# A change to a kernel

A Trainium2 kernel in Tile. Each change is traced through the code before it is run; then its result is given, and at the end why.

## The inputs

From the reference program:

~~~python
D_MODEL = 2048
BATCH = 1
SEQ = 256
DEPTH = 2
HEAD_DIM = 128
ROPE_THETA = 10000.0
NORM_EPS = 1e-6
Q_BLOCK = 128
GATHER_Q_BLOCK = 64
MLA_HEADS = 8
MLA_Q_RANK = 512
MLA_KV_RANK = 256
MLA_NOPE = 128
MLA_ROPE = 64
MLA_V = 128
DSA_HEADS = 8
IDX_HEADS = 16
IDX_DIM = 64
DSA_TOPK_MAX = 256
MOBA_HEADS = 8
MOBA_BLOCK = 256
MOBA_TOPK = 3
MOBA_Q_BLOCK = 32
DIL_HEADS = 8
DIL_PATTERNS = ((128, 1), (512, 4), (2048, 16))
D_FF = 4 * D_MODEL
EVEN_SPLITS = (MLA_Q_RANK, MLA_KV_RANK, MLA_ROPE, DSA_HEADS * HEAD_DIM, DSA_HEADS * HEAD_DIM, DSA_HEADS * HEAD_DIM, IDX_HEADS * IDX_DIM, IDX_DIM, IDX_HEADS)
EVEN_IN = sum(EVEN_SPLITS)
EVEN_OUT = MLA_HEADS * MLA_V + DSA_HEADS * HEAD_DIM
ODD_SPLITS = (MOBA_HEADS * HEAD_DIM,) * 3 + (DIL_HEADS * HEAD_DIM,) * 3
ODD_IN = sum(ODD_SPLITS)
ODD_OUT = (MOBA_HEADS + DIL_HEADS) * HEAD_DIM
N_EVEN = (DEPTH + 1) // 2
N_ODD = DEPTH // 2
kernel_name = 'hybrid_mla_dsa_moba_dilated'
_drawn_inputs = setup_inputs
def setup_inputs(seed: int = 0) -> dict:
    key = jax.random.key(seed)
    ks = jax.random.split(key, 14)
    def nrm(k, shape, fan_in):
        return jax.random.normal(k, shape, jnp.float32) * fan_in ** -0.5
    def gain(k, shape):
        return 1.0 + 0.02 * jax.random.normal(k, shape, jnp.float32)
    return {
        'x': jax.random.normal(ks[0], (BATCH, SEQ, D_MODEL), jnp.float32),
        'ln_mix': gain(ks[1], (DEPTH, D_MODEL)),
        'ln_mlp': gain(ks[2], (DEPTH, D_MODEL)),
        'ln_final': gain(ks[3], (D_MODEL,)),
        'e_w_in': nrm(ks[4], (N_EVEN, D_MODEL, EVEN_IN), D_MODEL),
        'e_g_q': gain(ks[5], (N_EVEN, MLA_Q_RANK)),
        'e_g_kv': gain(ks[6], (N_EVEN, MLA_KV_RANK)),
        'e_w_uq': nrm(ks[7], (N_EVEN, MLA_Q_RANK, MLA_HEADS * (MLA_NOPE + MLA_ROPE)), MLA_Q_RANK),
        'e_w_ukv': nrm(ks[8], (N_EVEN, MLA_KV_RANK, MLA_HEADS * (MLA_NOPE + MLA_V)), MLA_KV_RANK),
        'e_w_out': nrm(ks[9], (N_EVEN, EVEN_OUT, D_MODEL), EVEN_OUT),
        'o_w_in': nrm(ks[10], (N_ODD, D_MODEL, ODD_IN), D_MODEL),
        'o_w_out': nrm(ks[11], (N_ODD, ODD_OUT, D_MODEL), ODD_OUT),
        'mlp_w1': nrm(ks[12], (DEPTH, D_MODEL, D_FF), D_MODEL),
        'mlp_w2': nrm(ks[13], (DEPTH, D_FF, D_MODEL), D_FF),
    }
def setup_inputs(seed=0):
    import zlib
    import numpy as np
    out = dict(_drawn_inputs(seed))
    spreads = {}
    factors = {'ln_final': 25.655,
     'e_g_q': 8.0,
     'e_g_kv': 8.0,
     'ln_mlp': 8.0,
     'o_w_in': 8.0,
     'o_w_out': 8.0}
    for name, (base, spread) in spreads.items():
        noise = np.random.default_rng([zlib.crc32(name.encode()), seed]).standard_normal(out[name].shape)
        drawn = base * np.exp(spread * noise) if base else spread * noise
        out[name] = jnp.asarray(drawn.astype(out[name].dtype))
    for name, factor in factors.items():
        out[name] = (out[name] * factor).astype(out[name].dtype)
    return out
~~~

## The kernel

This version passes the check below. Parts that the changes do not touch are left out, as marked.

~~~python
# ... lines 1 to 7 stand in the diff
from concourse import mybir
from concourse._compat import with_exitstack
F32 = mybir.dt.float32
F32R = mybir.dt.float32r
I32 = mybir.dt.int32
AF = mybir.ActivationFunctionType
ALU = mybir.AluOpType
AX = mybir.AxisListType
PSUM = bass.MemoryType.PSUM
P = 128
S = 256
D = 2048
NT = S // P
KT = D // P
FF = 4 * D
HD = 128
NEG = -1.0e30
# ... lines 25 to 30 left out
KEYS = P + S
NG = 4 * KT + 6
CONSTS = (("ident", 128), ("cosT", S), ("sinT", S), ("cc64", 128), ("ss64", 128), ("causal", KEYS), ("dil", KEYS))
def shape_constants():
# ... lines 35 to 41 left out
    causal = np.where(k <= q, 0.0, NEG)
    n = np.zeros((S, S))
    for window, dil in ((128, 1), (512, 4), (2048, 16)):
        n += ((q - k) >= 0) & ((q - k) <= window) & ((q - k) % dil == 0)
    dilated = np.where(n > 0, np.log(np.maximum(n, 1.0)) / SC128, NEG)
    both = lambda a: np.concatenate([a[:P, :P], a[P:]], 1)
    c128, s128 = rope(128)
    c64, s64 = rope(64)
    rows = lambda a, b: np.concatenate([np.concatenate([a[:P], b[:P]], 1), np.concatenate([a[P:], b[P:]], 1)], 1)
    parts = [np.eye(P), np.concatenate([c128, c128], 1).T, np.concatenate([s128, -s128], 1).T, rows(c64, c64), rows(-s64, s64),
             both(causal), both(dilated)]
    return np.concatenate([a.astype(np.float32) for a in parts], 1)
@with_exitstack
def decoder_trunk(ctx, tc, const, x_in, ln_mix, ln_mlp, ln_final, e_w_in, e_g_q, e_g_kv, e_w_uq, e_w_ukv, e_w_out,
                  o_w_in, o_w_out, mlp_w1, mlp_w2, out):
    nc = tc.nc
    cpool = ctx.enter_context(tc.tile_pool(name="cpool", bufs=1))
    wpool = ctx.enter_context(tc.tile_pool(name="wpool", bufs=1))
    small = ctx.enter_context(tc.tile_pool(name="small", bufs=1))
    acc = ctx.enter_context(tc.tile_pool(name="acc", bufs=4, space=PSUM))
    ptr = ctx.enter_context(tc.tile_pool(name="ptr", bufs=2, space=PSUM))
    psc = ctx.enter_context(tc.tile_pool(name="psc", bufs=2, space=PSUM))
    uid = [0]
# ... lines 65 to 76 stand in the diff
    gains = cpool.tile([P, NG], F32, name="gains")
    xv = x_in[0].rearrange("(t p) d -> p t d", p=P)
    def load_x(a, b):
        nc.sync.dma_start(x[:, :, a:b], xv[:, :, a:b])
    load_x(0, 256)
    nc.sync.dma_start(ident, const[:, :P])
    warm = small.tile([P, 1], F32, name="warm")
    nc.vector.memset(warm, 0.0)
    nc.scalar.activation(warm, warm, AF.Exp)
    pend = deque()
    def tick(rate=1):
        for _ in range(min(rate, len(pend))):
            pend.popleft()()
    def idle(n):
        pend.extend([lambda: None] * n)
    def flush():
        tick(len(pend))
    slots = {"T4": 5, "v4": 2, "tk": 3}
    def take(pool, tag, shape, bufs, dt=F32):
        while slots[tag] == 0:
            pend.popleft()()
        slots[tag] -= 1
# ... lines 99 to 149 stand in the diff
        def rows(self, k0, n):
            ah, al = self.act
            wh, wl = self.w.get(k0, n)
            for kk in range(n):
                k = k0 + kk
# ... lines 155 to 184 stand in the diff
        v = small.tile([P, n], F32, name=nm("v"), tag="rs_v", bufs=2)
        nc.vector.tensor_scalar(v, ss, 1.0 / mean_over, EPS, op0=ALU.mult, op1=ALU.add)
        inverse_root(y, v, n)
    def inverse_root(y, v, n):
        b = small.tile([P, n], I32, name=nm("b"), tag="rs_b", bufs=2)
        t = small.tile([P, n], F32, name=nm("t"), tag="rs_t", bufs=2)
        nc.vector.tensor_scalar(b, v.bitcast(I32), 1, None, op0=ALU.logical_shift_right)
        nc.vector.tensor_scalar(y.bitcast(I32), b, -1.0, 1597463007.0, op0=ALU.mult, op1=ALU.add)
        for _ in range(3):
            nc.vector.scalar_tensor_tensor(t, y, -0.5, y, op0=ALU.mult, op1=ALU.mult)
            nc.vector.tensor_mul(t, t, v)
            nc.vector.scalar_tensor_tensor(y, t, 1.5, y, op0=ALU.add, op1=ALU.mult)
    def sumsq(dst, src):
        junk = wpool.tile([P, 512], F32, name=nm("junk"), tag="junk", bufs=1)
        nc.scalar.activation(junk[:, : src.shape[-1]], src, AF.Square, accum_out=dst)
    def scaled_transpose(src, gain, dst_h, dst_l):
        def part(k0):
            pt = ptr.tile([P, 2, S], F32, name=nm("pt"), tag="pt")
            for j in range(2):
                for t in range(NT):
                    transposed(pt[:, j, t * P : t * P + P], src(t, k0 + j))
            for j in range(2):
                k = k0 + j
                nc.scalar.activation(dst_h[:, k, :], pt[:, j, :], AF.Copy, scale=gain[:, k : k + 1])
                nc.vector.scalar_tensor_tensor(dst_l[:, k, :], pt[:, j, :], gain[:, k : k + 1], dst_h[:, k, :].bitcast(F32),
                                               op0=ALU.mult, op1=ALU.subtract)
        return [partial(part, k0) for k0 in range(0, dst_h.shape[1], 2)]
    def norm_block(i, n, ss, late=False):
# ... lines 213 to 217 left out
        parts = scaled_transpose(lambda t, k: x[:, t, n * 512 + k * P : n * 512 + (k + 1) * P],
                                gains[:, i * KT + 4 * n : i * KT + 4 * n + 4], xh[:, 4 * n : 4 * n + 4, :], xl[:, 4 * n : 4 * n + 4, :])
        return parts + [square] if late else parts
    def new_ss(n=4):
        return small.tile([P, NT, n], F32, name=nm("ss"))
    def finish_norm(ss):
        tot = small.tile([P, NT], F32, name=nm("tot"), tag="tot", bufs=2)
        r = small.tile([P, NT], F32, name=nm("r"))
        nc.vector.tensor_reduce(tot, ss, axis=AX.X, op=ALU.add)
        rsqrt(r, tot, NT, D)
        return r
    def rope(dst, src, nh, hd, t, r):
# ... lines 230 to 237 stand in the diff
        nc.vector.scalar_tensor_tensor(b[:, :, :h], v[:, :, h:], r, bc(ss[:, :h]), op0=ALU.mult, op1=ALU.mult)
        nc.vector.scalar_tensor_tensor(b[:, :, h:], v[:, :, :h], r, bc(ss[:, h:]), op0=ALU.mult, op1=ALU.mult)
        nc.vector.tensor_add(dst.rearrange("p (n d) -> p n d", d=hd), a, b)
    def rope_tables(pool, r):
        tab = pool.tile([P, 2, S], F32, name=nm("tab"))
        pend.append(partial(fill_tables, tab, r))
        return tab
    def fill_tables(tab, r):
        ones = wpool.tile([P, P], F32, name=nm("ones"), tag="junk", bufs=1)
# ... lines 247 to 253 stand in the diff
        nc.vector.tensor_mul(tab[:, 1, :], pd[:, :S], C["sinT"])
    def heads(pool, src, tab, rate=1):
        o = [bank((P, 2, S)) for _ in range(2)]
        w = Weights([src], KT)
        for i in range(KT // 2):
            wh, wl = w.get(2 * i, 2)
            for f in range(4):
                fs = slice(f * P, f * P + P)
                for kk in range(2):
                    k = 2 * i + kk
                    mm(o[f // 2][:, f % 2, :], (wh[:, kk, fs], wl[:, kk, fs]), (xh[:, k, :], xl[:, k, :]),
                       k == 0 and f % 2 == 0, k == KT - 1, skip_group_check=True)
            tick(rate)
# ... lines 267 to 274 stand in the diff
            nc.vector.tensor_mul(b[H:], o[j][:H], two(tab[:H, 1, :]))
            nc.vector.tensor_add(dst[:, 2 * j : 2 * j + 2, :], a, b)
        return dst
    def attend(pool, scores, bias, scale, values, oh, ol, o0, done):
        pr, po = {}, {}
        def weigh(h):
            ps = psc.tile([P, 512], F32, name=nm("ps"), tag="ps")
            mx = small.tile([P, 2], F32, name=nm("mx"), tag="mx", bufs=4)
            sm = pool.tile([P, KEYS], F32, name=nm("sm"), tag="sm", bufs=3)
            su = small.tile([P, 2], F32, name=nm("su"), tag="su", bufs=4)
            for t, (a, n) in enumerate(SPAN):
                scores(h, ps[:, a : a + n], t)
            for t, (a, n) in enumerate(SPAN):
# ... lines 288 to 304 left out
        def mix(h):
# ... lines 306 to 309 left out
            if h % 2:
                hi, lo = oh[:, o0 + h - 1 : o0 + h + 1, :], ol[:, o0 + h - 1 : o0 + h + 1, :]
# ... lines 312 to 315 left out
        def part(i):
            if 0 <= i - 3 < 4:
                mix(i - 3)
            if 0 <= i - 2 < 4:
                turn(i - 2)
            if i < 4:
                weigh(i)
        return [partial(part, i) for i in range(7)]
    def plain_transpose(tok, dst, done=None):
        def part(k0):
            n = min(2, nk - k0)
            pt = ptr.tile([P, 2, S], F32, name=nm("pt"), tag="pt")
            for j in range(n):
                for t in range(NT):
                    transposed(pt[:, j, t * P : t * P + P], tok[t][:, (k0 + j) * P : (k0 + j + 1) * P])
            dst(k0, n, pt[:, :n, :])
            if done and k0 + n == nk:
                done()
        nk = tok[0].shape[1] // P
# ... lines 335 to 337 left out
        nc.vector.tensor_tensor(lo, src, hi.bitcast(F32), op=ALU.subtract)
    def rotated(pool, o, hd, r, width=512):
# ... lines 340 to 345 left out
    def split_rows(pool, o, hd, r):
        tok = rotated(pool, o, hd, r)
        hi, lo = (take(pool, "T4", [P, 4, S], 5, F32R) for _ in range(2))
# ... lines 349 to 360 left out
        def f(h, o, t):
            nc.tensor.matmul(o, q[:, h, t * P : t * P + P], k[:, h, : SPAN[t][1]], start=True, stop=True)
# ... lines 363 to 366 left out
    def project_out(oT, w, ss, i):
        def finish(n, o):
# ... lines 369 to 371 left out
            pend.extend(norm_block(i, n, ss))
        cols = [w[:, n * 512 : n * 512 + 512] for n in range(4)]
        g = [TokenGemm(oT, KT, [cols[n]]) for n in range(2)]
        for n in range(2):
            for j in range(6):
                g[n].step(j)
                tick()
        flush()
        for n in range(2):
            for j in range(6, 8):
                g[n].step(j)
            finish(n, g[n].o)
# ... lines 384 to 390 stand in the diff
            nc.sync.dma_start(rows[n : n + g.shape[0], :], g)
            n += g.shape[0]
        pg = psc.tile([P, 512], F32, name=nm("pg"), tag="ps")
        transposed(pg[:, :n], rows[:n, :])
        nc.vector.tensor_copy(gains[:, at : at + n], pg[:, :n])
    def even_mixer(ss):
# ... lines 397 to 406 stand in the diff
            load_x(256, 512)
            parts[0][0]()
            g.rows(0, 1)
            g.w.load()
            parts[0][1]()
            g.rows(1, 1)
            load_x(512, 1024)
            g.w.load()
            parts[1][0]()
            g.step(1)
            parts[1][1]()
            load_x(1024, 1536)
            g.step(2)
            parts[0][2]()
            parts[2][0]()
            g.step(3)
            parts[2][1]()
            load_x(1536, 2048)
# ... lines 425 to 431 stand in the diff
                parts[n][2]()
            g.step(6)
            g.step(7)
            r = finish_norm(ss)
            tab = rope_tables(pool, r)
            cq = take(pool, "v4", [P, NT, 512], 2)
            s2 = small.tile([P, 2, NT], F32, name="s2")
            r2 = small.tile([P, 2, NT], F32, name="r2")
            for t in range(NT):
                nc.vector.tensor_scalar_mul(cq[:, t, :], g.o[t], r[:, t : t + 1])
                sumsq(s2[:, 0, t : t + 1], cq[:, t, :])
            rsqrt(r2[:, 0, :], s2[:, 0, :], NT, 512)
# ... lines 444 to 453 left out
            kk = [take(pool, "tk", [P, 2, 2, 128], 3) for _ in range(NT)]
# ... lines 455 to 476 left out
            def index_score(t, hp):
                n = SPAN[t][1]
                ps = psc.tile([P, 2, S], F32, name=nm("pi"), tag="ps")
# ... lines 480 to 489 left out
            def choose(t, i):
                a, n = SPAN[t]
                causal = C["causal"][:, a : a + n]
# ... lines 493 to 497 left out
                if i == TOPK // 8 - 1:
                    nc.vector.tensor_scalar(work[t], work[t], -2.0e38, NEG, op0=ALU.is_gt, op1=ALU.mult)
                    nc.vector.tensor_tensor(work[t], work[t], causal, op=ALU.min)
            for j in range(2):
                qi.append(split_rows(pool, gemm_tok(act, KT, [w[:, 3904 + j * 512 : 4416 + j * 512]]), 64, r))
            for hp in range(8):
                for t in range(NT):
                    pend.append(partial(index_score, t, hp))
            pend.append(lambda: give("T4", 4))
            for i in range(TOPK // 8):
                for t in range(NT):
                    pend.append(partial(choose, t, i))
            def latent_q(g):
# ... lines 511 to 517 stand in the diff
                    wl4 = wl[:, 0, :].rearrange("p (h c) -> p h c", c=192)
                    for h in range(4):
                        mm(pn[h // 2][:, h % 2, :], (wh4[:, h, :128], wl4[:, h, :128]), (cqh[:, k, :], cql[:, k, :]),
                           k == 0 and h % 2 == 0, k == 3, skip_group_check=True)
                    for t in range(NT):
                        c = slice(t * P, t * P + P)
                        mm(pe[:, t, :].rearrange("p (h c) -> p h c", c=64), (cqh[:, k, c], cql[:, k, c]),
                           (wh4[:, :, 128:], wl4[:, :, 128:]), k == 0 and t == 0, k == 3, skip_group_check=True)
                    tick()
                qn = take(pool, "T4", [P, 4, S], 5)
                for j in range(2):
                    nc.scalar.copy(qn[:, 2 * j : 2 * j + 2, :], pn[j])
                tok = rotated(pool, [pe[:, t, :] for t in range(NT)], 64, None, 256)
                qp = []
                def turn():
                    qp.append(pool.tile([P, 2, S], F32, name=nm("qp"), tag="qp", bufs=1))
                    for p in plain_transpose([tk[:, :256] for tk in tok], lambda k0, n, src: nc.scalar.copy(qp[0], src), lambda: give("tk", 2)):
                        p()
                pend.append(turn)
                return qn, qp
            def latent_kv(g):
# ... lines 539 to 545 stand in the diff
                        c = slice(t * P, t * P + P)
                        mm(pv[t].rearrange("p (h c) -> p h c", c=128), (ckh[:, k, c], ckl[:, k, c]),
                           [h[:, :, 128:] for h in wts[k]], k == 0, k == 1)
                tick()
                for k in range(2):
                    for h in range(4):
                        mm(pk[h // 2][:, h % 2, :], [a[:, h, :128] for a in wts[k]], (ckh[:, k, :], ckl[:, k, :]),
                           k == 0 and h % 2 == 0, k == 1, skip_group_check=True)
                tick()
                kn = take(pool, "T4", [P, 4, S], 5)
                for j in range(2):
                    nc.scalar.copy(kn[:, 2 * j : 2 * j + 2, :], pk[j])
# ... lines 558 to 560 left out
            for g in range(2):
# ... lines 562 to 569 left out
                pend.extend(attend(pool, scores, C["causal"], SCMLA, lambda h, t, v=vl: v[:, t, h * HD : (h + 1) * HD], oh, ol, 4 * g, heads_done))
                k = heads(pool, dsa_cols(1, g), tab, 2)
                pend.extend(attend(pool, dot128(q, k), dsa, SC128, lambda h, t, v=v: v[:, t, h * HD : (h + 1) * HD], oh, ol, 8 + 4 * g, heads_done))
            ss = new_ss()
            project_out((oh, ol), e_w_out[0], ss, 2)
        return ss
    def odd_mixer(ss):
# ... lines 577 to 586 stand in the diff
                    c0 = m * 3072 + g * 512
                    q = heads(pool, w[:, c0 : c0 + 512], tab)
                    k = heads(pool, w[:, c0 + 1024 : c0 + 1536], tab)
                    v = value_rows(pool, gemm_tok(act, KT, [w[:, c0 + 2048 : c0 + 2560]]), r)
                    pend.extend(attend(pool, dot128(q, k), C["dil"] if m else C["causal"], SC128,
                                       lambda h, t, v=v: v[:, t, h * HD : (h + 1) * HD], oh, ol, 8 * m + 4 * g, heads_done))
            ss = new_ss()
            project_out((oh, ol), o_w_out[0], ss, 3)
# ... lines 595 to 676 stand in the diff
        nc.vector.tensor_tensor_reduce(junk[:, : cs.stop - cs.start], x[:, t, cs], x[:, t, cs], 1.0 / D, pre[:, t : t + 1],
                                       op0=ALU.mult, op1=ALU.add, accum_out=v)
        inverse_root(r, v, 1)
        xt = x[:, t, :]
        nc.vector.tensor_scalar_mul(xt[:, :512], xt[:, :512], r)
# ... lines 682 to 688 stand in the diff
_INS = ["x", "ln_mix", "ln_mlp", "ln_final", "e_w_in", "e_g_q", "e_g_kv", "e_w_uq", "e_w_ukv", "e_w_out", "o_w_in",
        "o_w_out", "mlp_w1", "mlp_w2"]
def build(shapes):
    import concourse.bacc as _bacc
    nc = _bacc.Bacc("TRN2", target_bir_lowering=False, num_devices=1)
    args = [nc.dram_tensor(f"in_{n}_dram", list(s), F32, kind="ExternalInput").ap() for n, s in shapes.items()]
    args.append(nc.dram_tensor("out_0_dram", [1, S, D], F32, kind="ExternalOutput").ap())
    with tile.TileContext(nc, schedule_with_timeline_sim=True) as tc:
        decoder_trunk(tc, *args)
    return nc
def kernel(**inputs):
    from concourse.bass_utils import run_bass_kernel_spmd as _run
# ... lines 701 to 706 left out
~~~

## The check

Each version is built for the chip and then run in the instruction-level simulator with its race detector on. The run must end, and the outputs must be finite and agree with the reference within bounds. A version can fail by a data race, a semaphore race, a deadlock, NaN or inf, wrong values, a read of memory that it has not written, or a refusal by the build. The simulator fills memory that was never written with NaN and refuses most reads of bytes that still belong to an earlier tile. Tile gives a tile its slot at its first write; tiles of one tag take their slots in the order in which the code first writes them, while other ready work may be reordered; a deadlock over slots is found when the kernel is built.

## Change 1, to the kernel above

~~~diff
--- before.py
+++ after.py
@@ -1,7 +1,6 @@
 from collections import deque
 from contextlib import ExitStack
 from functools import partial
-from itertools import count
 import numpy as np
 import concourse.bass as bass
 import concourse.tile as tile
@@ -65,12 +64,22 @@
     def nm(s):
         uid[0] += 1
         return f"{s}_{uid[0]}"
-    cst = cpool.tile([P, sum(n for _, n in CONSTS)], F32, name="cst")
-    C, at = {}, 0
-    for name, n in CONSTS:
-        C[name] = cst[:, at : at + n]
-        at += n
-    ident = C["ident"]
+    ident = cpool.tile([P, P], F32, name="ident")
+    C, mix = {}, []
+    def load_constants(pool, names):
+        at, n = {}, 0
+        for name, w in CONSTS:
+            at[name] = n
+            n += w
+        t = pool.tile([P, sum(dict(CONSTS)[name] for name in names)], F32, name=nm("cst"))
+        n = begin = 0
+        for i, name in enumerate(names):
+            w = dict(CONSTS)[name]
+            C[name] = t[:, n : n + w]
+            n += w
+            if i + 1 == len(names) or at[names[i + 1]] != at[name] + w:
+                nc.sync.dma_start(t[:, begin:n], const[:, at[name] + w - (n - begin) : at[name] + w])
+                begin = n
     x = cpool.tile([P, NT, D], F32, name="x")
     xx = cpool.tile([P, KT, 2, S], F32R, name="xx")
     xh, xl = xx[:, :, 0, :], xx[:, :, 1, :]
@@ -99,51 +108,50 @@
         return pool.tile(shape, dt, name=nm(tag), tag=tag, bufs=bufs)
     def give(tag, n=1):
         slots[tag] += n
+    def raw_tile(n=1024):
+        return wpool.tile([P, 1024], F32, name=nm("raw"), tag="raw", bufs=6)[:, :n]
+    def half_tiles(n=1024):
+        return [wpool.tile([P, 1024], F32R, name=nm(h), tag=h, bufs=3)[:, :n] for h in ("wh", "wl")]
+    def split(hi, lo, raw, on=nc.vector):
+        nc.scalar.copy(hi, raw)
+        on.tensor_tensor(lo, raw, hi.bitcast(F32), op=ALU.subtract)
     class Weights:
         def __init__(self, srcs, nk, loads=None):
             self.srcs, self.width = srcs, sum(s.shape[-1] for s in srcs)
-            self.loads = deque(loads or [(k, min(4, nk - k)) for k in range(0, nk, 4)])
+            self.loads = deque(loads or [(k, 2) for k in range(0, nk, 2)])
             self.raw = deque()
-        def flat(self, tag, dt, n, bufs, size):
-            t = wpool.tile([P, size], dt, name=nm(tag), tag=tag, bufs=bufs)
-            return t[:, : n * self.width].rearrange("p (k n) -> p k n", n=self.width)
         def load(self):
             at, n = self.loads.popleft()
-            raw = self.flat("raw", F32, n, 3, 2048)
+            raw = raw_tile(n * self.width).rearrange("p (k n) -> p k n", n=self.width)
             c = 0
             for s in self.srcs:
                 w = s.shape[-1]
                 nc.sync.dma_start(raw[:, :, c : c + w], s[at * P : (at + n) * P, :].rearrange("(k p) n -> p k n", p=P))
                 c += w
             self.raw.append((at, n, raw))
-        def get(self, k, n, into=None):
+        def get(self, k, n):
             if not self.raw:
                 self.load()
-            at, m, raw = self.raw[0]
-            raw = raw[:, k - at : k - at + n, :]
-            if k + n == at + m:
-                self.raw.popleft()
-            hi, lo = into or (self.flat("wh", F32R, n, 3, 1024), self.flat("wl", F32R, n, 3, 1024))
-            nc.scalar.copy(hi, raw)
-            nc.vector.tensor_tensor(lo, raw, hi.bitcast(F32), op=ALU.subtract)
-            return hi, lo
+            assert self.raw[0][:2] == (k, n)
+            raw = self.raw.popleft()[2]
+            halves = [h.rearrange("p (k n) -> p k n", n=self.width) for h in half_tiles(n * self.width)]
+            split(*halves, raw)
+            return halves
     def mm(o, a, b, first, last, **kw):
         ah, al = a
         bh, bl = b
         nc.tensor.matmul(o, ah, bh, start=first, stop=False, **kw)
         nc.tensor.matmul(o, ah, bl, start=False, stop=False, **kw)
         nc.tensor.matmul(o, al, bh, start=False, stop=last, **kw)
-    turns = count()
-    def bank(shape=(P, 512), wide=False):
-        if wide and next(turns) % 6 >= 4:
-            return psc.tile(list(shape), F32, name=nm("acc"), tag="ps")
-        return acc.tile(list(shape), F32, name=nm("acc"), tag="acc")
+    def bank(shape=(P, 512), of=acc):
+        tag = {acc: "acc", ptr: "pt", psc: "ps"}[of]
+        return of.tile(list(shape), F32, name=nm("bank"), tag=tag)
     class TokenGemm:
-        def __init__(self, act, nk, srcs, wide=False, loads=None):
+        def __init__(self, act, nk, srcs, loads=None):
             self.act, self.nk = act, nk
             self.w = Weights(srcs, nk, loads)
             self.width = self.w.width
-            self.o = [bank(wide=wide) for _ in range(NT)]
+            self.o = [bank() for _ in range(NT)]
             self.steps = nk // 2
         def step(self, i):
             self.rows(2 * i, 2)
@@ -155,30 +163,12 @@
                 for t in range(NT):
                     c = slice(t * P, t * P + P)
                     mm(self.o[t][:, : self.width], (ah[:, k, c], al[:, k, c]), (wh[:, kk, :], wl[:, kk, :]), k == 0, k == self.nk - 1)
-    def gemm_tok(act, nk, srcs, rate=1, wide=False):
-        g = TokenGemm(act, nk, srcs, wide)
+    def gemm_tok(act, nk, srcs, rate=1):
+        g = TokenGemm(act, nk, srcs)
         for i in range(g.steps):
             g.step(i)
             tick(rate)
         return g.o
-    class FeatGemm:
-        def __init__(self, src, wide=False):
-            self.w = Weights([src], KT)
-            self.o = [bank((P, 2, S), wide) for _ in range(4)]
-            self.steps = KT // 2
-        def step(self, i):
-            wh, wl = self.w.get(2 * i, 2)
-            for f in range(4):
-                fs = slice(f * P, f * P + P)
-                for kk in range(2):
-                    k = 2 * i + kk
-                    nc.tensor.matmul(self.o[f], wh[:, kk, fs], xx[:, k], start=k == 0, stop=False, skip_group_check=True)
-                    nc.tensor.matmul(self.o[f][:, 0, :], wl[:, kk, fs], xx[:, k, 0], start=False, stop=k == KT - 1, skip_group_check=True)
-        def run(self):
-            for i in range(self.steps):
-                self.step(i)
-                tick()
-            return self.o
     def transposed(o, src):
         nc.tensor.transpose(o, src, ident[: src.shape[0], : src.shape[0]])
     def rsqrt(y, ss, n, mean_over):
@@ -230,8 +220,8 @@
         cc = C["cc64"][:, t * hd : t * hd + hd]
         ss = C["ss64"][:, t * hd : t * hd + hd]
         h = hd // 2
-        a = wpool.tile([P, 512], F32, name=nm("ra"), tag="ra", bufs=1)[:, : nh * hd].rearrange("p (n d) -> p n d", d=hd)
-        b = wpool.tile([P, 512], F32, name=nm("rb"), tag="rb", bufs=1)[:, : nh * hd].rearrange("p (n d) -> p n d", d=hd)
+        a = mix[-1].tile([P, 512], F32, name=nm("ra"), tag="ra", bufs=1)[:, : nh * hd].rearrange("p (n d) -> p n d", d=hd)
+        b = mix[-1].tile([P, 512], F32, name=nm("rb"), tag="rb", bufs=1)[:, : nh * hd].rearrange("p (n d) -> p n d", d=hd)
         v = src.rearrange("p (n d) -> p n d", d=hd)
         bc = lambda c: c.unsqueeze(1).to_broadcast([P, nh, c.shape[-1]])
         nc.vector.scalar_tensor_tensor(a, v, r, bc(cc), op0=ALU.mult, op1=ALU.mult)
@@ -247,7 +237,7 @@
         nc.vector.memset(ones, 1.0)
         pd = psc.tile([P, 512], F32, name=nm("pd"), tag="ps")
         for t in range(NT):
-            diag = wpool.tile([P, P], F32, name=nm("diag"), tag=("ra", "rb")[t], bufs=1)
+            diag = mix[-1].tile([P, P], F32, name=nm("diag"), tag=("ra", "rb")[t], bufs=1)
             nc.vector.tensor_scalar_mul(diag, ident, r[:, t : t + 1])
             nc.tensor.matmul(pd[:, t * P : t * P + P], ones, diag, start=True, stop=True)
         nc.vector.tensor_mul(tab[:, 0, :], pd[:, :S], C["cosT"])
@@ -267,8 +257,8 @@
         dst = take(pool, "T4", [P, 4, S], 5)
         H = HD // 2
         for j in range(2):
-            a = wpool.tile([P, 2, S], F32, name=nm("ra"), tag="ra", bufs=1)
-            b = wpool.tile([P, 2, S], F32, name=nm("rb"), tag="rb", bufs=1)
+            a = mix[-1].tile([P, 2, S], F32, name=nm("ra"), tag="ra", bufs=1)
+            b = mix[-1].tile([P, 2, S], F32, name=nm("rb"), tag="rb", bufs=1)
             two = lambda tb: tb.unsqueeze(1).to_broadcast([tb.shape[0], 2, S])
             nc.vector.tensor_mul(a, o[j], two(tab[:, 0, :]))
             nc.vector.tensor_mul(b[:H], o[j][H:], two(tab[H:, 1, :]))
@@ -384,7 +374,7 @@
         for n in range(2, 4):
             finish(n, gemm_tok(oT, KT, [cols[n]]))
     def load_gains(at, gs):
-        rows = wpool.tile([P, P], F32, name=nm("rows"), tag="ra", bufs=1)
+        rows = mix[-1].tile([P, P], F32, name=nm("rows"), tag="ra", bufs=1)
         n = 0
         for g in gs:
             g = g.rearrange("l (k p) -> (l k) p", p=P)
@@ -397,10 +387,11 @@
         w = e_w_in[0]
         with ExitStack() as st:
             pool = st.enter_context(tc.tile_pool(name="even", bufs=1))
+            mix.append(pool)
             oh = pool.tile([P, KT, S], F32R, name="oh")
             ol = pool.tile([P, KT, S], F32R, name="ol")
             act = (xh, xl)
-            g = TokenGemm(act, KT, [w[:, 0:512]], loads=[(0, 1), (1, 1), (2, 2)] + [(k, 4) for k in range(4, KT, 4)])
+            g = TokenGemm(act, KT, [w[:, 0:512]], loads=[(0, 1), (1, 1)] + [(k, 2) for k in range(2, KT, 2)])
             parts = [norm_block(0, n, ss, True) for n in range(4)]
             g.w.load()
             load_gains(0, [ln_mix])
@@ -425,7 +416,7 @@
             g.step(4)
             parts[3][0]()
             load_gains(2 * KT, [ln_mlp, e_g_q, e_g_kv])
-            nc.sync.dma_start(cst[:, P:], const[:, P:])
+            load_constants(pool, ("cosT", "sinT", "cc64", "ss64", "causal"))
             g.step(5)
             parts[3][1]()
             for n in range(1, 4):
@@ -511,7 +502,7 @@
                 wq = e_w_uq[0][:, g * 768 : (g + 1) * 768]
                 pn = [bank((P, 2, S)) for _ in range(2)]
                 pe = bank((P, NT, S))
-                wts = Weights([wq], 4, [(0, 2), (2, 2)])
+                wts = Weights([wq], 4, [(k, 1) for k in range(4)])
                 for k in range(4):
                     wh, wl = wts.get(k, 1)
                     wh4 = wh[:, 0, :].rearrange("p (h c) -> p h c", c=192)
@@ -539,7 +530,7 @@
                 wkv = e_w_ukv[0][:, g * 1024 : (g + 1) * 1024]
                 pv = [bank() for _ in range(2)]
                 pk = [bank((P, 2, S)) for _ in range(2)]
-                src, wts = Weights([wkv], 2), []
+                src, wts = Weights([wkv], 2, [(0, 1), (1, 1)]), []
                 for k in range(2):
                     wts.append([h[:, 0, :].rearrange("p (h c) -> p h c", c=256) for h in src.get(k, 1)])
                     for t in range(NT):
@@ -577,10 +568,12 @@
         w = o_w_in[0]
         with ExitStack() as st:
             pool = st.enter_context(tc.tile_pool(name="odd", bufs=1))
+            mix.append(pool)
             oh = pool.tile([P, KT, S], F32R, name="oh2")
             ol = pool.tile([P, KT, S], F32R, name="ol2")
             act = (xh, xl)
             r = finish_norm(ss)
+            load_constants(pool, ("cosT", "sinT", "causal", "dil"))
             tab = rope_tables(pool, r)
             for m in range(2):
                 for g in range(2):
@@ -595,82 +588,267 @@
         return ss
     def mlp(layer, ss, done, tail=None):
         w1, w2 = mlp_w1[layer], mlp_w2[layer]
-        NCH = 4
+        CHUNKS = (2, 3, 3, 3, 3, 2)
         with ExitStack() as st:
             pool = st.enter_context(tc.tile_pool(name=f"mlp{layer}", bufs=1))
-            def halves():
-                return (pool.tile([P, 16, S], F32R, name=nm("hh"), tag="hh", bufs=2),
-                        pool.tile([P, 16, S], F32R, name=nm("hl"), tag="hl", bufs=2))
-            def up(c):
-                hh, hl = halves()
-                for n in range(4):
-                    c0 = c * 2048 + n * 512
-                    o = FeatGemm(w1[:, c0 : c0 + 512], True).run()
-                    for j in range(0, 4, 2):
-                        f = slice(n * 4 + j, n * 4 + j + 2)
-                        both = pool.tile([P, 2, 2, S], F32, name=nm("both"), tag="both", bufs=2)
-                        a = pool.tile([P, 2, S], F32, name=nm("a"), tag="a", bufs=2)
-                        for i in range(2):
-                            nc.scalar.copy(both[:, i], o[j + i])
-                        nc.vector.tensor_add(a, both[:, :, 0, :], both[:, :, 1, :])
-                        nc.vector.scalar_tensor_tensor(a, a, 0.0, a, op0=ALU.max, op1=ALU.mult)
-                        nc.scalar.copy(hh[:, f, :], a)
-                        nc.vector.tensor_tensor(hl[:, f, :], a, hh[:, f, :].bitcast(F32), op=ALU.subtract)
-                return hh, hl
+            st.enter_context(tc.manual_schedule())
+            later = deque()
+            rr = small.tile([P, NT], F32, name=nm("rr"))
+            def rows(src, k):
+                return src[k * P : (k + 2) * P, :].rearrange("(k p) n -> p k n", p=P)
+            def wide_tiles(n):
+                return [pool.tile([P, 1792], F32R, name=nm(h), tag=h, bufs=2)[:, :n] for h in ("sh", "sl")]
+            class Step:
+                def load(self):
+                    self.raw = raw_tile()
+                    nc.sync.dma_start(self.raw.rearrange("p (k n) -> p k n", k=2), self.src)
+                def nothing(self):
+                    pass
+                sums = more_sums = split = product = end = nothing
+            class Unit:
+                def __init__(self, c, n):
+                    self.c, self.n, self.src = c, n, w1[:, (sum(CHUNKS[:c]) + n) * 512 :][:, :512]
+                    self.ready = False
+                def leave(self, o):
+                    self.a = pool.tile([P, 2, 4, 128], F32, name=nm("a"), tag="a", bufs=3)
+                    av = self.a.rearrange("p j (k t) n -> p (j k) (t n)", t=NT)
+                    for f in range(4):
+                        nc.scalar.copy(av[:, f], o[f][:, 1, :])
+                        nc.vector.tensor_add(av[:, f], o[f][:, 0, :], av[:, f])
+                    nc.scalar.activation(self.a, self.a, AF.Relu)
+                    nc.scalar.activation(self.a, self.a, AF.Square)
+                    self.ready = True
+                def build(self):
+                    def first():
+                        self.halves = [pool.tile([P, 2, 8, 128], F32R, name=nm(h), tag=f"{h}{self.n}", bufs=1) for h in ("ah", "al")]
+                        split(*(h[:, :, :4] for h in self.halves), self.a)
+                    def second():
+                        a = self.a
+                        t = self.t = pool.tile([P, 2, 4, 128], F32, name=nm("s"), tag="s", bufs=1)
+                        nc.vector.tensor_tensor(t[:, :, 0:2], a[:, :, 0:1].to_broadcast([P, 2, 2, 128]), a[:, :, 1:3], op=ALU.subtract)
+                    def third():
+                        a, t = self.a, self.t
+                        nc.vector.tensor_tensor(t[:, :, 2], a[:, :, 1], t[:, :, 1], op=ALU.subtract)
+                        nc.vector.tensor_tensor(t[:, :, 3], a[:, :, 3], t[:, :, 2], op=ALU.subtract)
+                    def last():
+                        split(*(h[:, :, 4:] for h in self.halves), self.t)
+                    return [first] if self.c == len(CHUNKS) - 1 else [first, second, third, last]
+                def slot(self, p, s):
+                    return [h[:, p, s, :] for h in self.halves]
+            class Up(Step):
+                def __init__(self, unit, i, on):
+                    self.unit, self.i, self.on = unit, i, on
+                    self.src = rows(unit.src, 2 * i)
+                def split(self):
+                    self.w = half_tiles()
+                    split(*self.w, self.raw, self.on)
+                def product(self):
+                    u, i = self.unit, self.i
+                    if i == 0:
+                        u.o = [bank((P, 2, S)) for _ in range(4)]
+                    if u.c + u.n == 0 and i == 5:
+                        flush()
+                    wh, wl = (w.rearrange("p (k n) -> p k n", k=2) for w in self.w)
+                    for f in range(4):
+                        fs = slice(f * P, f * P + P)
+                        for kk in range(2):
+                            k = 2 * i + kk
+                            nc.tensor.matmul(u.o[f], wh[:, kk, fs], xx[:, k], start=k == 0, stop=False, skip_group_check=True)
+                            nc.tensor.matmul(u.o[f][:, 0, :], wl[:, kk, fs], xx[:, k, 0], start=False, stop=k == KT - 1, skip_group_check=True)
+                def end(self):
+                    if self.i == KT // 2 - 1:
+                        self.unit.leave(self.unit.o)
+            class Plain(Step):
+                def __init__(self, block, i, units, cs, c, wide):
+                    self.block, self.i, self.units, self.cs, self.c, self.wide = block, i, units, cs, c, wide
+                    self.pairs = 2 * len(units)
+                    self.src = rows(w2[:, cs], 4 * sum(CHUNKS[:c]) + 2 * i)
+                    self.n = 2 * (cs.stop - cs.start)
+                def load(self):
+                    self.raw = raw_tile(self.n)
+                    nc.sync.dma_start(self.raw.rearrange("p (k n) -> p k n", k=2), self.src)
+                def split(self):
+                    self.w = wide_tiles(self.n) if self.wide else half_tiles(self.n)
+                    split(*self.w, self.raw)
+                def product(self):
+                    b, i, n = self.block, self.i, self.n // 2
+                    if i == 0:
+                        b["o"] = [bank(of=b["of"]) for _ in range(NT)]
+                    wh, wl = (w.rearrange("p (k n) -> p k n", k=2) for w in self.w)
+                    for kk in range(2):
+                        for t in range(NT):
+                            mm(b["o"][t][:, :n], self.units[i // 2].slot(i % 2, 2 * kk + t), (wh[:, kk], wl[:, kk]),
+                               i + kk == 0, i == self.pairs - 1 and kk == 1)
+                def end(self):
+                    if self.i == self.pairs - 1:
+                        for t in range(NT):
+                            add(t, self.cs, self.block["o"][t][:, : self.n // 2])
+            class Seven(Step):
+                PRODUCTS = ((0, 0, 1, 1), (0, 1, 6, 6), (1, 0, 4, 5), (1, 1, 5, 4), (2, 0, 2, 7), (2, 1, 7, 2), (3, 0, 3, 3))
+                def __init__(self, block, i, units, cs, c):
+                    self.block, self.i, self.units, self.cs = block, i, units, cs
+                    self.pairs = 2 * len(units)
+                    self.src = rows(w2[:, cs], 4 * sum(CHUNKS[:c]) + 2 * i)
+                def sums(self):
+                    self.t = pool.tile([P, 1024], F32, name=nm("T"), tag="T", bufs=2)
+                    b, t = (v.rearrange("p (s n) -> p s n", n=256) for v in (self.raw, self.t))
+                    nc.gpsimd.tensor_add(t[:, 0:2], b[:, 1:3], b[:, 0:1].to_broadcast([P, 2, 256]))
+                def more_sums(self):
+                    b, t = (v.rearrange("p (s n) -> p s n", n=256) for v in (self.raw, self.t))
+                    nc.vector.tensor_add(t[:, 2], t[:, 0], b[:, 2])
+                    nc.vector.tensor_add(t[:, 3], t[:, 2], b[:, 3])
+                def split(self):
+                    self.w = wide_tiles(1792)
+                    split(*(w[:, :768] for w in self.w), self.raw[:, 256:])
+                    split(*(w[:, 768:] for w in self.w), self.t)
+                def product(self):
+                    b, i = self.block, self.i
+                    if i == 0:
+                        b["o"] = [bank((P, 2, 256), of) for of in (psc, psc, ptr, ptr)]
+                    wh, wl = (w.rearrange("p (s n) -> p s n", n=256) for w in self.w)
+                    for q, j, sa, sb in self.PRODUCTS:
+                        mm(b["o"][q][:, j, :], self.units[i // 2].slot(i % 2, sa), (wh[:, sb - 1], wl[:, sb - 1]), i == 0 and j == 0,
+                           i == self.pairs - 1, skip_group_check=True)
+                def end(self):
+                    if self.i < self.pairs - 1:
+                        return
+                    o = self.block["o"]
+                    (p1, p6), (p7, p5), (p4, p3), (p2, _) = ((b[:, 0, :], b[:, 1, :]) for b in o)
+                    v = pool.tile([P, 2, 512], F32, name=nm("v"), tag="v", bufs=1)
+                    c1, u2, u3, u4 = v[:, 0, 256:], v[:, 1, 256:], v[:, 0, :256], v[:, 1, :256]
+                    nc.scalar.copy(c1, p1)
+                    nc.vector.tensor_tensor(u2, p6, c1, op=ALU.subtract)
+                    nc.vector.tensor_add(v[:, :, :256], o[1], u2.unsqueeze(1).to_broadcast([P, 2, 256]))
+                    nc.vector.tensor_add(u2, p2, c1)
+                    nc.vector.tensor_tensor(c1, p4, u3, op=ALU.subtract)
+                    nc.vector.tensor_add(u3, p5, u3)
+                    nc.vector.tensor_add(u4, p3, u4)
+                    for t in range(NT):
+                        later.append((None, partial(add, t, self.cs, v[:, t, :])))
             def add(t, cs, o):
                 nc.vector.scalar_tensor_tensor(x[:, t, cs], o, rr[:, t : t + 1], x[:, t, cs], op0=ALU.mult, op1=ALU.add)
-            def down(c, h):
-                last = c == NCH - 1
-                blocks = [slice(n * 512, n * 512 + 512) for n in range(4)]
-                if last and tail:
-                    blocks[3:] = [slice(1536, 1792)]
-                for n, cs in enumerate(blocks):
-                    o = gemm_tok(h, 16, [w2[c * 2048 : (c + 1) * 2048, cs]], wide=True)
-                    for t in range(NT):
-                        add(t, cs, o[t][:, : cs.stop - cs.start])
-                    if last:
-                        done(n, cs)
-                if last and tail:
-                    cs = slice(1792, 2048)
-                    wh, wl = halves()
-                    wts = Weights([w2[c * 2048 : (c + 1) * 2048, cs]], 16)
-                    for k in range(0, 16, 2):
-                        wts.get(k, 2, (wh[:, k : k + 2, :], wl[:, k : k + 2, :]))
-                    hh, hl = h
-                    for t in range(NT):
-                        o = bank()
-                        for k in range(16):
-                            ts = slice(t * P, t * P + P)
-                            mm(o[:, :256], (hh[:, k, ts], hl[:, k, ts]), (wh[:, k, :], wl[:, k, :]), k == 0, k == 15)
-                        add(t, cs, o[:, :256])
-                        tail(t, cs)
-            prev = up(0)
-            r = finish_norm(ss)
-            rr = small.tile([P, NT], F32, name=nm("rr"))
-            nc.vector.tensor_mul(rr, r, r)
-            for c in range(1, NCH):
-                cur = up(c)
-                down(c - 1, prev)
-                prev = cur
-            down(NCH - 1, prev)
+            class Call(Step):
+                def __init__(self, f):
+                    self.f = f
+                def load(self):
+                    pass
+                def product(self):
+                    self.f()
+            class Last(Step):
+                def __init__(self, j, k, cs, wide):
+                    self.wide, self.src = wide, w2[k * P : (k + 4) * P, cs].rearrange("(k p) n -> p k n", p=P)
+                def load(self):
+                    self.raw = raw_tile()
+                    nc.sync.dma_start(self.raw.rearrange("p (k n) -> p k n", k=4), self.src)
+                def split(self):
+                    w = wide_tiles(1024) if self.wide else half_tiles()
+                    split(*w, self.raw)
+                    self.w = [h.rearrange("p (k n) -> p k n", k=4) for h in w]
+            units = [[Unit(c, n) for n in range(m)] for c, m in enumerate(CHUNKS)]
+            last = len(CHUNKS) - 1
+            def ups(c, on):
+                return [Up(u, i, on) for u in units[c] for i in range(KT // 2)]
+            def downs(c):
+                seq = []
+                for n in range(4):
+                    block = {"of": psc}
+                    cs = slice(n * 512, n * 512 + 512)
+                    for i in range(2 * CHUNKS[c]):
+                        seq.append(Seven(block, i, units[c], cs, c) if n < 3 else Plain(block, i, units[c], cs, c, True))
+                return seq
+            def woven(a, b):
+                out, i = [], 0
+                for j, s in enumerate(b):
+                    while i < len(a) and i * len(b) <= j * len(a):
+                        out.append(a[i])
+                        i += 1
+                    out.append(s)
+                return out + a[i:]
+            order = ups(0, nc.vector)
+            def begin():
+                flush()
+                r = finish_norm(ss)
+                nc.vector.tensor_mul(rr, r, r)
+                for u in units[0]:
+                    u.ready = False
+                    for part in u.build():
+                        part()
+            order.append(Call(begin))
+            for c in range(last):
+                order += woven(ups(c + 1, nc.gpsimd), downs(c))
+            blocks = [slice(n * 512, n * 512 + 512) for n in range(4)]
+            if tail:
+                blocks[3] = slice(1536, 1792)
+            for n, cs in enumerate(blocks):
+                block = {"of": acc}
+                for i in range(2 * CHUNKS[last]):
+                    order.append(Plain(block, i, units[last], cs, last, i % 2 == 0))
+                order.append(Call(partial(done, n, cs)))
+            def queue_units(p):
+                for c in range(1, last + 1):
+                    for u in units[c]:
+                        if u.ready and p >= free[c - 1].get(u.n, 0):
+                            u.ready = False
+                            later.extend((u, part) for part in u.build())
+            free, use = [{} for _ in CHUNKS], {}
+            for p, s in enumerate(order):
+                if isinstance(s, (Plain, Seven)):
+                    u = s.units[s.i // 2]
+                    free[u.c][u.n] = p + 1
+                    use.setdefault((u.c, u.n), p)
+            need = {p: units[c][n] for (c, n), p in use.items()}
+            if tail:
+                cs, k0 = slice(1792, 2048), 4 * sum(CHUNKS[:last])
+                ends = [Last(j, k0 + 4 * j, cs, j % 2 == 0) for j in range(CHUNKS[last])]
+                order += ends
+            for p in range(-7, len(order)):
+                at = lambda q: order[q] if 0 <= q < len(order) else Call(None)
+                at(p + 7).load()
+                at(p + 2).split()
+                at(p + 3).more_sums()
+                at(p + 5).sums()
+                if p < 0:
+                    continue
+                while p in need and any(u is need[p] for u, _ in later):
+                    later.popleft()[1]()
+                at(p).product()
+                at(p).end()
+                queue_units(p + 1)
+                if later:
+                    later.popleft()[1]()
+                tick()
+            if tail:
+                for t in range(NT):
+                    o = bank()
+                    for k in range(4 * CHUNKS[last]):
+                        wh, wl = (h[:, k % 4, :] for h in ends[k // 4].w)
+                        mm(o[:, :256], units[last][k // 4].slot(k // 2 % 2, 2 * (k % 2) + t), (wh, wl), k == 0, k == 4 * CHUNKS[last] - 1)
+                    add(t, cs, o[:, :256])
+                    tail(t, cs)
     ss = even_mixer(new_ss())
     ss2 = new_ss()
     mlp(0, ss, lambda n, cs: pend.extend(norm_block(1, n, ss2)))
     ss = odd_mixer(ss2)
     ss3 = new_ss()
     fpool = ctx.enter_context(tc.tile_pool(name="fpool", bufs=1))
-    gf = fpool.tile([P, D], F32, name="gf")
-    nc.sync.dma_start(gf, ln_final.unsqueeze(0).to_broadcast([P, D]))
+    gf = {}
     ov = out[0].rearrange("(t p) d -> t p d", p=P)
     pre = small.tile([P, NT], F32, name="pre")
+    def last_gains(cs):
+        g = fpool.tile([P, 512], F32, name=nm("gf"), tag="gf", bufs=1)[:, : cs.stop - cs.start]
+        nc.sync.dma_start(g, ln_final[cs].unsqueeze(0).to_broadcast([P, cs.stop - cs.start]))
+        return g
     def both(n, cs):
+        gf = last_gains(cs)
         for t in range(NT):
             sumsq(ss3[:, t, n : n + 1], x[:, t, cs])
-            nc.vector.tensor_mul(x[:, t, cs], x[:, t, cs], gf[:, cs])
+            nc.vector.tensor_mul(x[:, t, cs], x[:, t, cs], gf)
         if n == 3:
             nc.vector.tensor_reduce(pre, ss3, axis=AX.X, op=ALU.add)
             nc.vector.tensor_scalar(pre, pre, 1.0 / D, EPS, op0=ALU.mult, op1=ALU.add)
     def leave(t, cs):
+        if t == 0:
+            gf[0] = last_gains(cs)
         v = small.tile([P, 1], F32, name=nm("v"))
         r = small.tile([P, 1], F32, name=nm("r"))
         junk = wpool.tile([P, 512], F32, name=nm("junk"), tag="junk", bufs=1)
@@ -682,7 +860,7 @@
         nc.scalar.activation(xt[:, 512:1024], xt[:, 512:1024], AF.Copy, scale=r)
         nc.vector.tensor_scalar_mul(xt[:, 1024:1536], xt[:, 1024:1536], r)
         nc.scalar.activation(xt[:, 1536 : cs.start], xt[:, 1536 : cs.start], AF.Copy, scale=r)
-        nc.vector.scalar_tensor_tensor(xt[:, cs], xt[:, cs], r, gf[:, cs], op0=ALU.mult, op1=ALU.mult)
+        nc.vector.scalar_tensor_tensor(xt[:, cs], xt[:, cs], r, gf[0], op0=ALU.mult, op1=ALU.mult)
         for h in range(0, D, 512):
             nc.sync.dma_start(ov[t][:, h : h + 512], xt[:, h : h + 512])
     mlp(1, ss, both, leave)
~~~

### Trace

1. Hunks in order.
 - The `count` import goes.
 - The 1664-column `cst` becomes `ident` plus `load_constants`, with per-mixer tiles.
 - `raw` becomes 6 x 4 KiB, `wh`/`wl` stay 3 deep, and loads default to 2 k-tiles.
 - `bank` takes a pool, and `FeatGemm` goes.
 - `ra`/`rb` and the gain rows move to `mix[-1]`.
 - `latent_q` and `latent_kv` load single k-tiles.
 - `mlp` is rewritten as a list of steps under `tc.manual_schedule()`, with a seven-product block multiply, Pool adds, and tags `a s T sh sl v ah0..2 al0..2`.
 - `gf` becomes a 512-column tile.

2. Constants. Offsets are ident 0, cosT 128, sinT 384, cc64 640, ss64 768, causal 896, dil 1280. The even list is contiguous: one DMA, n=1152, source `const[:, 128:1280]`. In the odd list, after sinT, 896 != 640, so columns 0:512 come from 128:640. At the end n=1280, begin=512, source 896:1664. Both match. Even calls it after `g.step(4)`, before `rope_tables`; odd calls it before its own. `mix.append(pool)` precedes `load_gains`, so `mix[-1]` exists at its first use.

3. Does `assert self.raw[0][:2] == (k, n)` ever trip? The first gemm gets (0,1), (1,1), then (2,2), (4,2), matching its loads. `heads` and `gemm_tok` ask for (2i, 2), the default. `latent_q` asks (k,1) for 4 and `latent_kv` (k,1) for 2, both matching. Widths 2*512, 768 and 1024 fit 1024. `latent_kv` holds 2 of 3 half pairs.

4. Algebra of `Seven`. In `a`, slot 2k+t gives 0=A11, 1=A21, 2=A12, 3=A22 (token block, k block). `second` gives slot 4=A11-A21 and 5=A11-A12; `third` gives 6=A21-A11+A12 and 7=A22-slot 6. For the weights, sb 1,2,3 = B12, B21, B22; T gives 4=B11+B12, 5=B11+B21, 6=B11+B12+B21, 7=all.
 - u2 = p6-p1. p7+u2 = A12(B11+B12+B21) - A11B12. p4 minus that is A12B22 + A11B12 = C12. p5 plus that is A11B11 + A12B21 = C11.
 - p5+u2 = A21B11 + A21B21 + (A12-A11)B21. Adding p3 gives A21B11 + A22B21 = C21.
 - p1+p2 = C22.

 `c1` is overwritten only after `u2 = p2 + c1`, and the unpacking of `o` follows the (q, j) pairs. Exact.

5. Bits of PSUM. Start is set at `i == 0 and j == 0`, and PRODUCTS issues j=0 before j=1 in each bank. The Trainium skill's PSUM page says a flagged matmul clears the bank's bits and a later unflagged one overwrites where the bit is clear. So j=1 overwrites first, then accumulates. Vector combinations read one PSUM input each (`o[1]` with `u2`, `p6` with `c1`). `leave` copies half 1 out, then adds half 0. Pool operands (`raw`, `T`, `wh`, `wl`) are all SBUF, legal for it.

6. Raw ring. Iteration p runs `load(p+7)`, then `split(p+2)`. Held before the load are p+2..p+6, five tiles; the new one is the sixth of six. `sums` at p+5 and `more_sums` at p+3 both precede the split at p+2. It closes with no slack.

7. Could `T`, 2 deep and live for q=p+3..p+5, need three? That requires three neighbouring `Seven`s. `woven` with 24/16 gives a b a b a a b; with 24/24, a b a b; with 16/24 (c=4), a b0 b1 a b2 a b3 b4 a. No three b's are adjacent, and each chunk starts with a. Two suffice.

8. `sh`/`sl`, live for p..p+2, follow the same count. At the seam: b22 a15 b23, then wide, half, wide, half, Call. Any window of three has at most two wide. `Last` 0 is wide and `Last` 1 half, both kept to the end with free slots. Half tiles are 3 deep for a window of three.

9. Units. `ah0` is one deep; `queue_units` waits for `free[c-1]`. For chunk 2, unit 0 frees after b19, unit 1 after b21, unit 2 after b23, while first uses are B0, B2, B4 of the next chunk. The `while p in need` loop drains FIFO before the product. For c=0, a23 falls after b15 (23*16=368 > 360); unit 2 of chunk 1 is ready there and is used only at B4. Unit (5,1) is ready at a15, before Plain step i=2. `a` is three deep, and the fourth is written at A7, after the builds were forced or popped.

10. `v` is one deep, with deferred adds reading it. Are they popped before the next block end? At most about 12 build parts queue at a chunk's end and one pops per position. The next block end is about 12 positions on and its successor another 12. The adds run in time. The last Seven adds, queued at b17 of c=4, are followed by over a dozen positions before any `done`.

11. Banks. Ups use the 4 `acc`, Sevens 2 `ps` + 2 `pt`, block 3 of `downs` 2 `ps`, and the last chunk 2 `acc` after all ups. `pend` items that need `pt` are flushed at i==5 and in `begin`, before any Seven. The new norm parts, which overwrite `xx`, come only after the last Up.

12. Coverage. CHUNKS sums to 16, so w1 columns reach 8192 and w2 k-tiles reach 64. `Last` starts at 4*14=56 and 60, with slot (k//2%2, 2(k%2)+t), matching the layout. Block 3 takes 1536:1792 and the tail 1792:2048. `gf` in `both` is local; `leave` fills `gf[0]` at t=0.

13. Space in `mlp1`, bytes per partition. `ah`/`al` 49152, `a` 12288, `s` 4096, `T` 8192, `sh`/`sl` 28672, `v` 4096: 106496. wpool 24576+24576+2048=51200. cpool 512+16384+32768+288=49952. fpool 2048. The sum is 209696 against about 208 KiB, leaving about 3,100 for `small`. Its printed tiles, at 32 bytes each: `ss` 5, `r` 4, `tot` 2, `rs_*` 6, `s2`/`r2` 2, `mx`/`su` 8, `rr` 2, `pre`, `warm`, and four in `leave`, about 1.1 KiB. Some `small` tiles may be in left-out lines, but about 2 KiB remain. The even mixer shrinks: constants 5120 against 6656, `ra`/`rb` only moved.

14. Order. Every wait for a slot in the new loop points back to code written earlier, so in-order queues form no cycle. What `manual_schedule` does inside the builder is not printed. Rounding growth from the sums is small: operands keep high and low halves, and the later mixer has only one 256-key block to choose from.

15. Weighing. No fault was found. The riskiest access is the third-in-window `T` or `sh` tile, closed by the interleaving of `woven`. The residual risks are the margin of about 3,100 bytes and the unseen scheduling call. The forecast is a pass.

Verdict before the run: it passes the check (chance of passing: 81 in 100).

### Result

The version passed the check. It also gave the right result on a Trainium2 chip.

## Why change 1 passed

A near version deadlocked:

~~~text
DeadlockException: Deadlock detected!
Tile T_1003_5564 (needed by I-5718, InstTensorTensor from kernel.py::609) is waiting for a slot of tag 'T' of pool 'mlp0' (bufs=2); all of that tag's slots are held by T_1022_5639, T_1031_5700.
Tile raw_1039_5776 (needed by I-5777, InstDMACopy from kernel.py::604) is waiting for a slot of tag 'raw' of pool 'wpool' (bufs=6); all of that tag's slots are held by raw_1004_5566, raw_1019_5631, raw_1023_5659, raw_1028_5692, raw_1032_5719, raw_1035_5749.
If the tiles on a line above must be live at the same time, raise bufs= for their tag or give some of them another tag.
  line 883, in kernel: nc = build({n: a.shape for n, a in arrays.items()})
[cut]
~~~

From that version to this one (the hunks that bear on the fault; 3 others are left out):

~~~diff
--- before.py
+++ after.py
@@ -606,8 +606,4 @@
                     pass
                 sums = more_sums = split = product = end = nothing
-            def combine(t, a):
-                return [lambda: nc.vector.tensor_tensor(t[:, :, 0:2], a[:, :, 0:1].to_broadcast([P, 2, 2, 128]), a[:, :, 1:3], op=ALU.subtract),
-                        lambda: nc.vector.tensor_tensor(t[:, :, 2], a[:, :, 1], t[:, :, 1], op=ALU.subtract),
-                        lambda: nc.vector.tensor_tensor(t[:, :, 3], a[:, :, 3], t[:, :, 2], op=ALU.subtract)]
             class Unit:
                 def __init__(self, c, n):
@@ -628,10 +623,15 @@
                         self.halves = [pool.tile([P, 2, 8, 128], F32R, name=nm(h), tag=f"{h}{self.n}", bufs=1) for h in ("ah", "al")]
                         split(*(h[:, :, :4] for h in self.halves), self.a)
+                    def second():
+                        a = self.a
+                        t = self.t = pool.tile([P, 2, 4, 128], F32, name=nm("s"), tag="s", bufs=1)
+                        nc.vector.tensor_tensor(t[:, :, 0:2], a[:, :, 0:1].to_broadcast([P, 2, 2, 128]), a[:, :, 1:3], op=ALU.subtract)
+                    def third():
+                        a, t = self.a, self.t
+                        nc.vector.tensor_tensor(t[:, :, 2], a[:, :, 1], t[:, :, 1], op=ALU.subtract)
+                        nc.vector.tensor_tensor(t[:, :, 3], a[:, :, 3], t[:, :, 2], op=ALU.subtract)
                     def last():
-                        split(*(h[:, :, 4:] for h in self.halves), t)
-                    if self.c == len(CHUNKS) - 1:
-                        return [first]
-                    t = pool.tile([P, 1024], F32, name=nm("T"), tag="T", bufs=2).rearrange("p (j s n) -> p j s n", s=4, n=128)
-                    return [first] + combine(t, self.a) + [last]
+                        split(*(h[:, :, 4:] for h in self.halves), self.t)
+                    return [first] if self.c == len(CHUNKS) - 1 else [first, second, third, last]
                 def slot(self, p, s):
                     return [h[:, p, s, :] for h in self.halves]
~~~

The place most easily broken is the two-slot tag `"T"`. `sums` for step p+5 first writes a `T` tile, and `split` at p+2 last reads one. At the end of an iteration, the tiles of the `Seven` steps among p+3, p+4 and p+5 are therefore live. `woven` never puts three `Seven` steps in a row, so two slots are enough, but none is spare.

In the near version, `build` also took a tile of `tag="T"`, and the lambdas from `combine` wrote it later, when popped from `later`. The message names `T_1003_5564`, needed by an `InstTensorTensor`, waiting while `T_1022_5639` and `T_1031_5700` hold both slots. Those two are likely `Seven` tiles. Their releasing `split` is written in a later iteration, behind the blocked subtraction, so neither can proceed. The six held `raw` tiles are likely the consequence, since the splits that free them are stuck too.

The deciding line is `tag="s", bufs=1`, taken inside `second`. One slot suffices because `later` is first in, first out: a unit's `last` pops before the next unit's `second`. The rule comes from the code and the message: a tile takes its slot at its first write, and one tag's live tiles must fit its `bufs`. The build and run passed, and the chip result was right.

The trace in hindsight. Steps 6 and 7 decided it. The five held `raw` tiles plus one, and the pattern a b0 b1 a b2 a b3 b4, recount correctly. `T` is used only by `Seven` here, but no step checked the one-slot tag `s` or its first-in, first-out use, which is the line the near version lacks.

Step 10 is false in "The next block end is about 12 positions on" for the c=4 segment: from its start, b5 is the tenth position, and later `Seven` block ends there are also 10 apart. In the c=0 segment, b3 is the ninth position and the `Seven` block ends are 10 apart as well. The adds still pop in time.

Step 14 rested on an unseen scheduling call, and step 13's margin on left-out `small` tiles. The result settles both doubts for this build.

To carry over. When a software-pipelined loop defers work through a queue, count each tag's live tiles from first write to last read at the point where the deferred write is issued, including every other user of that tag.
